# A change to a kernel

A Trainium2 kernel in raw Bass. Each change is traced through the code before it is run; then its result is given, and at the end why.

## The inputs

From the reference program:

~~~python
D_MODEL = 1024
BATCH = 1
SEQ = 256
DEPTH = 2
D_FF = 2816
MLA_HEADS = 4
MLA_Q_LORA = 384
MLA_KV_LORA = 256
MLA_NOPE = 128
MLA_ROPE = 64
MLA_V = 128
MLA_W = MLA_HEADS * MLA_V
MLSTM_HEADS = 4
MLSTM_DH = 128
MLSTM_W = MLSTM_HEADS * MLSTM_DH
MLSTM_CONV = 4
RET_HEADS = 4
RET_DH = 128
RET_W = RET_HEADS * RET_DH
N_BRANCH = 3
Q_BLOCK = 128
CHUNK = 128
ROPE_THETA = 10000.0
NORM_EPS = 1e-5
NEG_INF = -1e30
DN_ALPHA = (2 * DEPTH) ** 0.25
DN_BETA = (8 * DEPTH) ** -0.25
IN_SPLITS = (MLA_Q_LORA, MLA_KV_LORA, MLA_ROPE,
             MLSTM_W, MLSTM_W, MLSTM_W,
             MLSTM_HEADS, MLSTM_HEADS, MLSTM_W,
             RET_W, RET_W, RET_W, RET_W,
             N_BRANCH * D_MODEL)
IN_COLS = sum(IN_SPLITS)
kernel_name = 'hybrid_mla_mlstm_retention_macaron_deepnorm'
~~~

The reference program's inputs, by name, type and shape:

~~~text
x: float32 [1, 256, 1024]
positions: int32 [1, 256]
ffn1_w_gate: float32 [2, 1024, 2816]
ffn1_w_up: float32 [2, 1024, 2816]
ffn1_w_down: float32 [2, 2816, 1024]
ln1_g: float32 [2, 1024]
ln1_b: float32 [2, 1024]
w_in: float32 [2, 1024, 7880]
mla_q_norm_g: float32 [2, 384]
mla_w_uq: float32 [2, 384, 768]
mla_kv_norm_g: float32 [2, 256]
mla_w_ukv: float32 [2, 256, 1024]
mlstm_conv_w: float32 [2, 4, 1024]
mlstm_conv_b: float32 [2, 1024]
mlstm_gate_b: float32 [2, 8]
mlstm_norm_g: float32 [2, 512]
ret_norm_g: float32 [2, 512]
w_br_mla: float32 [2, 512, 1024]
w_br_mlstm: float32 [2, 512, 1024]
w_br_ret: float32 [2, 512, 1024]
gate_b: float32 [2, 3, 1024]
w_out: float32 [2, 1024, 1024]
ln2_g: float32 [2, 1024]
ln2_b: float32 [2, 1024]
ffn2_w_gate: float32 [2, 1024, 2816]
ffn2_w_up: float32 [2, 1024, 2816]
ffn2_w_down: float32 [2, 2816, 1024]
ln3_g: float32 [2, 1024]
ln3_b: float32 [2, 1024]
~~~

## The kernel

This version passes the check below. Parts that the changes do not touch are left out, as marked.

~~~python
from contextlib import ExitStack
import concourse.bass as bass
import numpy as np
from concourse import mybir
F32 = mybir.dt.float32
F32R = mybir.dt.float32r
I32 = mybir.dt.int32
ALU = mybir.AluOpType
ACT = mybir.ActivationFunctionType
AX = mybir.AxisListType
P = 128
DEPTH, SEQ, D_MODEL, D_FF = 2, 256, 1024, 2816
TT = SEQ // P
KC = D_MODEL // P
HEADS, DH = 4, 128
ROPE = 64
Q_LORA, KV_LORA = 384, 256
QC, VC = Q_LORA // P, KV_LORA // P
# ... lines 19 to 21 left out
MLA_SCALE = (DH + ROPE) ** -0.5
HEAD_SCALE = DH ** -0.5
# ... lines 24 to 27 left out
UNIT = 2048
RING = 5
# ... lines 30 to 37 left out
LINE = 64
C_MQ, C_MV, C_GATES, C_MO = 704, 1728, 2240, 2248
C_RQ, C_RK, C_RV, C_RG, C_GL = 2760, 3272, 3784, 4296, 4808
PARAM_SIZES = dict(ln_g=24, ln_b=24, q_g=QC, kv_g=VC, conv_w=CONV * 8, conv_b=8, ml_g=4, rt_g=4,
# ... lines 42 to 46 left out
CONST_SIZES = dict(ident=P, ones=P, mask=384, pmask=384, decay=HEADS * 384, sel=HEADS * P,
# ... lines 48 to 59 left out
def constants():
# ... lines 61 to 71 left out
    for h in range(HEADS):
# ... lines 73 to 78 left out
    for n, half in enumerate((DH // 2, ROPE // 2)):
# ... lines 80 to 85 left out
def build(nc, a):
    ctx = ExitStack()
    at = [nc.sbuf_base]
    def place(name, shape, dt, offset):
        return nc.alloc_sbuf_tensor_at(name, shape, dt, offset=offset)
    def sb(name, shape, dt=F32):
        nbytes = 4 * int(np.prod(shape[1:]))
        t = place(name, shape, dt, region(nbytes, LINE if nbytes >= 512 else 32))
        return t
    def region(nbytes, line=LINE):
        start = at[0] + line - 1 & -line
        at[0] = start + nbytes
        return start
    def sem(name):
        return ctx.enter_context(nc.semaphore(name))
    cst = sb("cst", [P, NCONST])
    par_all = sb("par_all", [P, DEPTH, NPAR])
    tables = sb("tables", [P, 4, SEQ])
    cos_r, sin_r, cos_m, sin_m = (tables[:, n, :] for n in range(4))
    r_raw = region(4 * RING * UNIT)
    raw, wlo = place("raw", [P, RING, UNIT], F32, r_raw), place("wlo", [P, RING, UNIT], F32R, r_raw)
    whi = sb("whi", [P, RING, UNIT], F32R)
# ... lines 108 to 113 stand in the diff
    rstd = sb("rstd", [P, TT])
    shift = sb("shift", [P, TT])
    mx = sb("mx", [P, HEADS, 2])
# ... lines 117 to 125 stand in the diff
    hhi = place("hhi", [P, 2 * SEQ], F32R, r_u2 + 4096)
    hlo = place("hlo", [P, 2 * SEQ], F32R, r_u2 + 6144)
    z = place("z", [P, TT, D_MODEL], F32, r_u2)
    hhi_last = place("hhi_last", [P, 2 * SEQ], F32R, r_u2 + 8192)
    hlo_last = place("hlo_last", [P, 2 * SEQ], F32R, r_u2 + 10240)
    gsum = place("gsum", [P, 2 * SEQ], F32, r_u2 + 12288)
    usum = place("usum", [P, 2 * SEQ], F32, r_u2 + 14336)
# ... lines 133 to 145 stand in the diff
    rows_all = place("rows_all", [P, 2 * SEQ], F32, r_rows + 3072)
    row_m = rows_all[0:HEADS, :]
    hst = place("hst", [P, 4, 4, 6], F32, r_rows)
    hmv = place("hmv", [P, 4, 4, 2], F32, r_rows + 384)
    hsd = place("hsd", [P, 4, 4], F32, r_rows + 512)
# ... lines 151 to 163 stand in the diff
    q_nope = place("q_nope", [P, HEADS, SEQ], F32, r_b + 1024)
# ... lines 165 to 171 stand in the diff
    ml_v = place("ml_v", [P, TT, HEADS, DH + 1], F32, r_mv)
    gate = place("gate", [P, 4, SEQ], F32, r_mv)
    rq = place("rq", [P, HEADS, SEQ], F32, r_rq)
    rk = place("rk", [P, HEADS, SEQ], F32, r_rk)
    pos_i = place("pos_i", [P, SEQ], I32, r_y)
    pos_f = place("pos_f", [P, SEQ], F32, r_y + 1024)
    ang = place("ang", [P, SEQ], F32, r_y + 2048)
    turns = place("turns", [P, SEQ], F32, r_y + 3072)
    whole = place("whole", [P, SEQ], F32, r_y + 4096)
    ps = ctx.enter_context(nc.psum_tensor("ps", [P, 8, 512], F32))
# ... lines 182 to 184 left out
    def par_col(l, name, n):
        o = PARAM_AT[name] + n
        return par_all[:, l, o:o + 1]
    ident, ones = C("ident"), C("ones")
    square_loaded, const_loaded = sem("square_loaded"), sem("const_loaded")
    x_loaded, out_stored = [sem(f"x_loaded{t}") for t in range(TT)], sem("out_stored")
    w_loaded = [sem(f"w_loaded{s}") for s in range(RING)]
    c2_loaded = sem("c2_loaded")
    w_hi, w_lo, w_used = sem("w_hi"), sem("w_lo"), sem("w_used")
# ... lines 194 to 213 left out
    rot_copied, rot_parts, rotated = sem("rot_copied"), sem("rot_parts"), sem("rotated")
# ... lines 215 to 217 left out
    mo_ready, rg_ready = sem("mo_ready"), sem("rg_ready")
    s_done, s_masked, s_max, s_negmax = sem("s_done"), sem("s_masked"), sem("s_max"), sem("s_negmax")
    s_exp, s_rsum, s_probs = sem("s_exp"), sem("s_rsum"), sem("s_probs")
    p_turned, p_copied, mla_done = sem("p_turned"), sem("p_copied"), sem("mla_done")
    f_pre, f_abs, f_exp, f_log = sem("f_pre"), sem("f_abs"), sem("f_exp"), sem("f_log")
    log_f, g_row_ready, a_row_ready, m_row_ready = sem("log_f"), sem("g_row"), sem("a_row"), sem("m_row")
    gm_row_ready, floor_ready, a_turned, a_copied = sem("gm_row"), sem("floor_row"), sem("a_turned"), sem("a_copied")
    bc_done, bc_copied, decay_arg, decay_ready = sem("bc_done"), sem("bc_copied"), sem("decay_arg"), sem("decay_ready")
    ml_scored, ml_probs, ml_summed = sem("ml_scored"), sem("ml_probs"), sem("ml_summed")
# ... lines 227 to 233 stand in the diff
    def done_no(n):
        return n + 1
    def load_no(n):
        own = [l * U_LAYER + MIX_BASE + 4 for l in range(DEPTH)]
        return n // RING + 1 - sum(c <= n and c % RING == n % RING for c in own)
    def w_low(n):
        return wlo[:, n % RING, 0:size_of(n)]
# ... lines 241 to 248 left out
    def tile_no(stage, t):
        return stage * TT + t + 1
    def half_no(stage, t, half):
        return (stage * TT + t) * 2 + half + 1
    MIX_SIZE = ([2048] * 4 + [KC * C2] + [2048] * 4 + [QC * 384] * 2 + [VC * 1024]
# ... lines 254 to 257 left out
    def flat(ap):
        return ap.rearrange("p a b -> p (a b)")
# ... lines 260 to 263 left out
    PROJ = ["c0", "c1", "c2", "qk0", "qk1", "qk2", "qk3", "qn0", "qr", "qn1", "kn0", "kn1", "v0", "v1",
            "rq0", "rq1", "rk0", "rk1", "rv0", "rv1", "mo0", "mo1", "rg0", "rg1"]
    SMALL = ["rms", "S0", "S1", "T0", "T1", "pv0", "S2", "S3", "pv1", "T2", "T3", "bc0"]
    BANK = {n: 4 + i % 4 for i, n in enumerate(PROJ)} | {n: i % 4 for i, n in enumerate(SMALL)}
# ... lines 268 to 274 left out
    def _(sp):
# ... lines 276 to 280 left out
        def load(n, src, shape):
            if n >= RING:
                sp.wait_ge(w_used, done_no(n - RING))
            sp.dma_start(raw[:, n % RING, 0:int(np.prod(shape))].rearrange("p (a b) -> p a b", a=shape[0]), src)\
              .then_inc(w_loaded[n % RING], 16)
        def chunks(src):
            return src.rearrange("(k p) n -> p k n", p=P)
        def load_in(l, m, lo, n):
            load(l * U_LAYER + MIX_BASE + m, chunks(a["w_in"][l, :, lo:lo + n]), (KC, n))
        def load_half(l, m, lo, half):
            rows = slice(half * D_MODEL // 2, (half + 1) * D_MODEL // 2)
            load(l * U_LAYER + MIX_BASE + m, chunks(a["w_in"][l, rows, lo:lo + 512]), (KC // 2, 512))
        def ffn(l, w):
            base = l * U_LAYER + FFN_BASE[w]
            wg, wu, wd = (a[f"ffn{w + 1}_w_{n}"] for n in ("gate", "up", "down"))
            def cols(src, f):
                return chunks(src[l, :, f * FB:(f + 1) * FB])
            def rows(f):
                return chunks(wd[l, f * FB:(f + 1) * FB, :])
            if l == w == 0:
                for n, src in enumerate((cols(wg, 0), cols(wu, 0))):
                    dst = raw[:, n, :].rearrange("p (a b) -> p a b", a=KC)
                    sp.dma_start(dst[:, 0:KC // 2, :], src[:, 0:KC // 2, :]).then_inc(half_loaded[n], 16)
                    sp.dma_start(dst[:, KC // 2:, :], src[:, KC // 2:, :]).then_inc(w_loaded[n], 16)
                    if n == 0:
                        load_x(1)
            else:
                load(base, cols(wg, 0), (KC, FB))
                load(base + 1, cols(wu, 0), (KC, FB))
            for j in range(1, NF):
                load(base + 3 * j - 1, cols(wg, j), (KC, FB))
                load(base + 3 * j, cols(wu, j), (KC, FB))
                load(base + 3 * j + 1, rows(j - 1), (2, D_MODEL))
            load(base + 3 * NF - 1, rows(NF - 1), (2, D_MODEL))
        def mixer(l):
# ... lines 316 to 322 left out
            dst = raw[:, n % RING, 0:KC * C2].rearrange("p (a b) -> p a b", a=KC)
            for c0, lo, width in ((0, 512, 192), (192, C_GATES, 32), (C2 - HEADS, C_GATES + HEADS, HEADS)):
                sp.dma_start(dst[:, :, c0:c0 + width], chunks(a["w_in"][l, :, lo:lo + width]))\
                  .then_inc(c2_loaded, 16)
            for i in range(4):
                load_in(l, 5 + i, C_MQ + 256 * i, 256)
            for i in range(2):
                load(m0 + 9 + i, chunks(a["mla_w_uq"][l, :, 384 * i:384 * i + 384]), (QC, 384))
# ... lines 331 to 337 stand in the diff
            for b in range(3):
                for h in range(2):
                    for i in range(2):
                        load_in(l, 22 + 6 * b + 3 * h + i, C_GL + b * D_MODEL + 512 * h + 256 * i, 256)
                    load(m0 + 24 + 6 * b + 3 * h, chunks(a["w_br"][l, b, :, 512 * h:512 * h + 512]), (HEADS, 512))
            for i in range(MIX_OUT):
# ... lines 344 to 349 left out
        for i, dst in enumerate((g_row, b_row)):
            sp.dma_start(dst[:, :], a["ln_rows"][DEPTH - 1, 2, i, :].partition_broadcast(P)).then_inc(rows_loaded, 16)
        for half in range(2 * TT):
            t, part = half // 2, slice(512 * (half % 2), 512 * (half % 2) + 512)
            sp.wait_ge(out_ready, half + 1)
            sp.dma_start(a["out"][0, t * P:(t + 1) * P, part], z[:, t, part]).then_inc(out_stored, 16)
        sp.wait_ge(out_stored, 2 * TT * 16)
    @block.gpsimd
    def _(pool):
# ... lines 359 to 365 left out
        for n in range(4):
# ... lines 367 to 369 left out
            pool.tensor_scalar(ang[:, :], pos_f[:, :], C("invf", 1, n // 2), None, ALU.mult).then_inc(angle_step, 1)
            pool.wait_ge(angle_step, s0 + 1)
            pool.tensor_scalar(turns[:, :], ang[:, :], 1 / TWO_PI, quarter, ALU.mult, ALU.add).then_inc(angle_step, 1)
# ... lines 373 to 375 left out
            pool.tensor_scalar(turns[:, :], turns[:, :], ROUND, None, ALU.subtract).then_inc(angle_step, 1)
            for i, part in enumerate((PI_A, PI_B, PI_C)):
                pool.wait_ge(angle_step, s0 + 4 + 2 * i)
                pool.tensor_scalar(whole[:, :], turns[:, :], part, None, ALU.mult).then_inc(angle_step, 1)
                pool.wait_ge(angle_step, s0 + 5 + 2 * i)
                pool.tensor_tensor(ang[:, :], ang[:, :], whole[:, :], ALU.subtract).then_inc(angle_step, 1)
# ... lines 382 to 386 left out
        for n in (1, 3):
            pool.tensor_scalar(tables[:, n, :], tables[:, n, :], C("sign", 1, n // 2), None,
                               ALU.mult).then_inc(sign_ready, 1)
    @block.scalar
    def _(act):
# ... lines 392 to 397 left out
        def ffn(l, w):
            base = l * U_LAYER + FFN_BASE[w]
            nth = nth_ffn(l, w)
            def tile_silu(t):
# ... lines 402 to 405 left out
                act.activation(silu[:, t * SEQ:(t + 1) * SEQ], ps[:, TILE_BANK[t], 0:SEQ], ACT.Silu).then_inc(tok_silu, 1)
# ... lines 407 to 411 left out
            def silu_of(j):
# ... lines 413 to 417 left out
                act.activation(silu[:, :], gsum[:, :], ACT.Silu).then_inc(silu_done, 1)
# ... lines 419 to 437 left out
        def scale_x(stage, t):
            act.wait_ge(rows_turned, half_no(stage, t, 1))
            tok = slice(t * P, (t + 1) * P)
            for k in range(4, KC):
                src = ps[:, 5, (k - 4) * P:(k - 3) * P]
                if stage == 0:
                    last = act.activation(xf[:, k, tok], src, ACT.Copy)
                else:
                    l, w = (stage - 1) // 3, (stage - 1) % 3
                    last = act.activation(xf[:, k, tok], src, ACT.Identity, bias=par_col(l, "ln_b", 8 * w + k),
                                          scale=par_col(l, "ln_g", 8 * w + k))
            last.then_inc(x_upper, 1)
        def layer_norm(l, w):
            turn = l * 3 + w
            act.activation(warm[:, :], C("eps", 1), ACT.Sqrt)
            for t in range(TT):
# ... lines 454 to 462 left out
        def mixer(l):
            m0 = l * U_LAYER + MIX_BASE
            def copy(dst, job, lo=0, n=512, func=ACT.Copy, src=slice(0, P)):
                return act.activation(dst, ps[src, BANK[job], lo:lo + n], func)
            def swap(job, half):
                copy(rot[:, :], job)
                for p0 in range(0, P, half):
                    p1 = p0 ^ half
                    last = copy(rot_sw[p0:p0 + half, :], job, src=slice(p1, p1 + half))
# ... lines 472 to 478 left out
            def pt_copy(h):
                act.wait_ge(p_turned, l * 4 + (h + 1))
                copy(pt[:, h % 2, :], f"T{h}", 0, 384).then_inc(p_copied, 1)
            def bc_copy(p):
                act.wait_ge(bc_done, l * 2 + (p + 1))
                copy(flat(bc[:, 2 * p:2 * p + 2, :]), f"bc{p}").then_inc(bc_copied, 1)
# ... lines 485 to 490 stand in the diff
                               bias=C("eps", 1)).then_inc(h_std, 1)
            hi(m0 + 2)
            hi(m0 + 3)
            if l == 0:
                act.wait_ge(sign_ready, 2)
                act.activation(tables[:, :, :], tables[:, :, :], ACT.Sin).then_inc(sin_ready, 1)
# ... lines 497 to 499 left out
            copy(flat(lat[:, 0:2, :]), "c0").then_inc(lat_copied, 1)
            hi(m0 + 6)
            act.wait_ge(w_used, done_no(m0 + 3))
            copy(flat(lat[:, 2:4, :]), "c1").then_inc(lat_copied, 1)
            hi(m0 + 7)
            act.wait_ge(w_used, done_no(m0 + 4))
            copy(lat[:, 4, :], "c2", 0, SEQ).then_inc(lat_copied, 1)
            for p0 in (0, ROPE):
                copy(rot[p0:p0 + ROPE, 0:SEQ], "c2", SEQ, SEQ, src=slice(0, ROPE))
            for i in range(4):
                p0, p1 = 32 * i, 32 * (1 - i % 2)
                last = copy(rot_sw[p0:p0 + 32, 0:SEQ], "c2", SEQ, SEQ, src=slice(p1, p1 + 32))
            last.then_inc(rot_copied, 1)
            act.activation(row_i[:, :], ps[ROPE:ROPE + HEADS, BANK["c2"], SEQ:], ACT.Identity,
                           bias=par_col(l, "i_b", 0)[ROPE:ROPE + HEADS, :])
            act.activation(row_f[:, :], ps[96:96 + HEADS, BANK["c2"], SEQ:], ACT.Identity,
                           bias=par_col(l, "f_b", 0)[96:96 + HEADS, :]).then_inc(f_pre, 1)
# ... lines 517 to 527 left out
            copy(flat(q_nope[:, 0:2, :]), "qn0").then_inc(q_copied, 1)
            act.wait_ge(w_used, done_no(m0 + 10))
            act.wait_ge(rotated, l * 6 + 1)
            swap("qr", 32).then_inc(rot_copied, 1)
            copy(flat(q_nope[:, 2:4, :]), "qn1").then_inc(q_copied, 1)
            hi(m0 + 13)
            act.wait_ge(k_done, l + 1)
            copy(flat(k_nope[:, 0:2, :]), "kn0").then_inc(k_copied, 1)
            copy(flat(k_nope[:, 2:4, :]), "kn1").then_inc(k_copied, 1)
            hi(m0 + 14)
            act.wait_ge(conv_tap, l * 32 + 16)
            act.activation(ml_qk[:, 0:4, :], ml_qk[:, 0:4, :], ACT.Silu).then_inc(qk_silu, 1)
# ... lines 540 to 545 left out
            act.activation(row_t[:, :], row_t[:, :], ACT.Ln, bias=C("one")[0:HEADS, :]).then_inc(f_log, 1)
            act.wait_ge(conv_tap, l * 32 + 32)
            act.activation(ml_qk[:, 4:8, :], ml_qk[:, 4:8, :], ACT.Silu).then_inc(qk_silu, 1)
# ... lines 549 to 555 left out
            swap("rq0", 64).then_inc(rot_copied, 1)
# ... lines 557 to 561 left out
            swap("rq1", 64).then_inc(rot_copied, 1)
# ... lines 563 to 569 left out
            swap("rk0", 64).then_inc(rot_copied, 1)
            decay(0)
            decay(1)
            hi(m0 + 19)
            act.wait_ge(w_used, done_no(m0 + 15))
            act.wait_ge(rotated, l * 6 + 5)
            swap("rk1", 64).then_inc(rot_copied, 1)
            hi(m0 + 20)
            bc_copy(1)
            hi(m0 + 21)
# ... lines 580 to 597 stand in the diff
                for h in range(2):
                    for i in range(3):
                        hi(m0 + 26 + 6 * b + 3 * h + i)
                        if i == 2:
                            continue
                        act.wait_ge(w_used, done_no(m0 + 22 + 6 * b + 3 * h + i))
                        act.wait_ge(branch_added, turn * 4 + (2 + i if h else 1))
                        if b == h == 0:
                            act.wait_ge(ml_summed, l * 4 + 4)
                        for c in range(2):
                            last = act.activation(gate[:, 2 * i + c, :], ps[:, GATE_BANK[i], c * SEQ:(c + 1) * SEQ],
                                                  ACT.Sigmoid, bias=par_col(l, "gate_b", KC * b + 4 * h + 2 * i + c))
# ... lines 610 to 612 left out
        def hi_half(n, half):
            part = slice(half * UNIT // 2, (half + 1) * UNIT // 2)
            act.wait_ge(w_loaded[n] if half else half_loaded[n], 16)
            act.activation(whi[:, n, part], raw[:, n, part], ACT.Copy).then_inc(w_hi if half else half_hi, 1)
# ... lines 617 to 634 left out
    def _(dve):
        def lo(n):
            dve.wait_ge(w_hi, done_no(n))
            dve.tensor_tensor(w_low(n), raw[:, n % RING, 0:size_of(n)], whi[:, n % RING, 0:size_of(n)].bitcast(F32),
                              ALU.subtract).then_inc(w_lo, 1)
        def ffn(l, w):
            base = l * U_LAYER + FFN_BASE[w]
            nth = nth_ffn(l, w)
            def tile_product(t):
# ... lines 644 to 648 left out
                part = slice(t * SEQ, (t + 1) * SEQ)
                dve.scalar_tensor_tensor(out=hid[:, part], in0=ps[:, TILE_BANK[t] + 1, 0:SEQ], scalar=0.5 / ALPHA,
                                         in1=silu[:, part], op0=ALU.mult, op1=ALU.mult).then_inc(tok_hid, 1)
            def tile_split():
# ... lines 653 to 655 left out
                dve.tensor_tensor(hlo[:, :], ps[:, FFN_UP + 1, :], hhi[:, :].bitcast(F32), ALU.subtract).then_inc(hid_lo, 1)
# ... lines 657 to 660 left out
            def product(j):
# ... lines 662 to 672 left out
                dve.scalar_tensor_tensor(out=hid[:, :], in0=up, scalar=0.5 / ALPHA, in1=silu[:, :],
                                         op0=ALU.mult, op1=ALU.mult).then_inc(prod_done, 1)
            def split(j):
# ... lines 676 to 681 left out
                dve.tensor_tensor(dst_lo[:, :], hid[:, :], dst_hi[:, :].bitcast(F32),
                                  ALU.subtract).then_inc(hid_lo, 1)
# ... lines 684 to 700 left out
        def split_x(stage, t, half):
            part, tok = slice(4 * half, 4 * half + 4), slice(t * P, (t + 1) * P)
            dve.tensor_copy(xhi[:, part, tok], xf[:, part, tok]).then_inc(x_hi, 1)
            dve.wait_ge(x_hi, half_no(stage, t, half))
            dve.tensor_tensor(xlo[:, part, tok], xf[:, part, tok], xhi[:, part, tok].bitcast(F32),
                              ALU.subtract).then_inc(x_ready, 1)
        def scale_x(stage, t):
            dve.wait_ge(rows_turned, half_no(stage, t, 0))
            tok = slice(t * P, (t + 1) * P)
            if stage == 0:
                last = dve.tensor_copy(xf[:, 0:4, tok], ps[:, 4, :].rearrange("p (k n) -> p k n", k=4))
            else:
                l, w = (stage - 1) // 3, (stage - 1) % 3
                for k in range(4):
                    last = dve.tensor_scalar(xf[:, k, tok], ps[:, 4, k * P:(k + 1) * P], par_col(l, "ln_g", 8 * w + k),
                                             par_col(l, "ln_b", 8 * w + k), ALU.mult, ALU.add)
# ... lines 717 to 719 left out
        def layer_norm(l, w):
# ... lines 721 to 728 left out
            def aggregate(t):
                dve.wait_ge(ln_stats, turn * 4 + (2 * t + 2))
                dve.bn_aggr(mv[:, t, :], flat(stats[:, t, :, :])).then_inc(ln_var, 1)
# ... lines 732 to 735 left out
            def store_rows(t):
                dve.wait_ge(rows_loaded, 32)
                dve.wait_ge(ln_var, tile_no(turn, t))
                for c in range(2):
                    if c:
                        invert(t)
                    part = slice(512 * c, 512 * c + 512)
                    dve.scalar_tensor_tensor(out=z[:, t, part], in0=ps[:, 2 * t + c, :], scalar=mv[:, t, 0:1],
                                             in1=g_row[:, part], op0=ALU.subtract, op1=ALU.mult).then_inc(rows_scaled, 1)
                for c in range(2):
                    part = slice(512 * c, 512 * c + 512)
                    dve.wait_ge(rows_scaled, 2 * t + c + 1)
                    dve.scalar_tensor_tensor(out=z[:, t, part], in0=z[:, t, part], scalar=rstd[:, t:t + 1],
                                             in1=b_row[:, part], op0=ALU.mult, op1=ALU.add).then_inc(out_ready, 1)
            def normalise(t):
                dve.scalar_tensor_tensor(out=shift[:, t:t + 1], in0=mv[:, t, 0:1], scalar=-1.0, in1=rstd[:, t:t + 1],
                                         op0=ALU.mult, op1=ALU.mult).then_inc(ln_shift, 1)
                dve.tensor_scalar(z[:, t, 0:512], ps[:, 2 * t, :], mv[:, t, 0:1], rstd[:, t:t + 1],
                                  ALU.subtract, ALU.mult).then_inc(rows_lo, 1)
# ... lines 755 to 777 left out
        def mixer(l):
            m0 = l * U_LAYER + MIX_BASE
            def stt(out, in0, scalar, op0, in1, op1):
                return dve.scalar_tensor_tensor(out=out, in0=in0, scalar=scalar, in1=in1, op0=op0, op1=op1)
            def rotate(r, dst, cos, sin, n=2):
# ... lines 783 to 786 left out
                dve.wait_ge(rot_copied, l * 6 + (r + 1))
                dve.tensor_tensor(wide(rot), wide(rot), factors[0], ALU.mult)
                dve.tensor_tensor(wide(rot_sw), wide(rot_sw), factors[1], ALU.mult).then_inc(rot_parts, 1)
                dve.wait_ge(rot_parts, l * 6 + (r + 1))
                if dst is None:
                    for i in range(2):
                        r_h = slice(ROPE * i, ROPE * i + ROPE)
                        last = dve.tensor_tensor(q_rope[r_h, i::2, :], wide(rot)[r_h], wide(rot_sw)[r_h], ALU.add)
                    last.then_inc(rotated, 1)
                else:
                    dve.tensor_tensor(dst, wide(rot), wide(rot_sw), ALU.add).then_inc(rotated, 1)
            def conv(i):
                dve.wait_ge(conv_copied, l * 4 + (i + 1))
                dve.wait_ge(conv_pad, l + 1)
                for n, tap in enumerate(range(CONV - 1, -1, -1)):
                    for c, j in enumerate((2 * i, 2 * i + 1)):
                        col = par_col(l, "conv_w", 8 * tap + j)
                        shifted = conv_in[:, j, tap:tap + SEQ]
                        if n == 0:
                            dve.tensor_scalar(ml_qk[:, j, :], shifted, col, par_col(l, "conv_b", j),
                                              ALU.mult, ALU.add).then_inc(conv_tap, 1)
                        else:
                            dve.wait_ge(conv_tap, l * 32 + (8 * i + 2 * (n - 1) + c + 1))
                            stt(ml_qk[:, j, :], shifted, col, ALU.mult, ml_qk[:, j, :], ALU.add).then_inc(conv_tap, 1)
            def scores(h):
# ... lines 812 to 814 left out
                stt(sc[:, h % 2, :], ps[:, BANK[f"S{h}"], 0:384], MLA_SCALE, ALU.mult, C("mask"),
# ... lines 816 to 821 left out
                dve.tensor_scalar(mx[:, h, :], mx[:, h, :], -1.0, None, ALU.mult).then_inc(s_negmax, 1)
            def probs(h):
# ... lines 824 to 826 left out
                for q, (c0, c1) in enumerate(((0, P), (P, 3 * P))):
                    last = dve.tensor_scalar(sc[:, h % 2, c0:c1], sc[:, h % 2, c0:c1], rinv[:, h, q:q + 1],
                                             None, ALU.mult)
                last.then_inc(s_probs, 1)
            def split_y(n, src):
                hi_p, lo_p = (flat(t[:, n // 2, 2 * (n % 2):2 * (n % 2) + 2, :]) for t in (yhi, ylo))
                dve.tensor_copy(hi_p, src).then_inc(y_hi, 1)
                dve.wait_ge(y_hi, l * 6 + (n + 1))
                dve.tensor_tensor(lo_p, src, hi_p.bitcast(F32), ALU.subtract).then_inc(y_lo, 1)
            def y_mla(p):
                dve.wait_ge(mla_done, l * 2 + (p + 1))
                split_y(p, ps[:, BANK[f"pv{p}"], :])
            def args(h):
# ... lines 840 to 845 left out
                stt(sc[:, h % 2, 0:SEQ], bc[:, h, :], a_col[:, 0, 0, h:h + 1], ALU.subtract,
                    C("pmask", SEQ), ALU.add)
                stt(sc[:, h % 2, SEQ:384], bc[:, h, P:SEQ], a_col[:, 0, 1, h:h + 1], ALU.subtract,
                    C("pmask", P, SEQ), ALU.add).then_inc(decay_arg, 1)
            def weigh(h):
                dve.wait_ge(ml_scored, l * 4 + (h + 1))
                dve.wait_ge(decay_ready, l * 4 + (h + 1))
                stt(sc[:, h % 2, :], ps[:, BANK[f"mS{h}"], 0:384], HEAD_SCALE, ALU.mult, sc[:, h % 2, :],
                    ALU.mult).then_inc(ml_probs, 1)
            def ml_scale(n):
                for i in range(2):
                    den = ps[:, BANK[f"mpv{2 * n + i}"], DH::SEQ]
                    dve.wait_ge(ml_summed, l * 4 + (2 * n + i + 1))
                    stt(hq[:, n, i, :], den, -1.0, ALU.mult, a_col[:, 1, :, 2 * n + i], ALU.max).then_inc(den_step, 1)
                for i in range(2):
                    den = ps[:, BANK[f"mpv{2 * n + i}"], DH::SEQ]
# ... lines 862 to 866 left out
                for i in range(2):
                    num = halves(ps[:, BANK[f"mpv{2 * n + i}"], :])[:, :, 0:DH]
                    dve.tensor_tensor(halves(hn[:, n, i * SEQ:(i + 1) * SEQ]), num,
                                      hq[:, n, i, :].unsqueeze(2).broadcast_to([P, TT, DH]), ALU.mult)\
                       .then_inc(h_scaled, 1)
            def head_rows(n, k):
                return hn[:, n, k * DH:(k + 1) * DH] if n < 2 else ps[:, BANK[f"rpv{n - 2}"], k * DH:(k + 1) * DH]
# ... lines 874 to 883 left out
                last.then_inc(h_var, 1)
            def head_invert(g):
                dve.wait_ge(h_std, l * 2 + (g + 1))
                dve.reciprocal(hsd[:, 2 * g:2 * g + 2, :], hsd[:, 2 * g:2 * g + 2, :]).then_inc(h_rstd, 1)
            def head_norm(n):
                dve.wait_ge(h_rstd, l * 2 + (n // 2 + 1))
# ... lines 890 to 909 stand in the diff
                    dve.wait_ge(rt_summed, l * 2 + 1)
                stt(pt[:, h % 2, :], ps[:, BANK[f"rS{h}"], 0:384], HEAD_SCALE, ALU.mult,
                    C("decay", 384, 384 * h), ALU.mult).then_inc(rt_probs, 1)
            dve.memset(conv_in[:, :, 0:CONV - 1], 0.0).then_inc(conv_pad, 1)
            for i in range(2):
                dve.memset(q_rope[ROPE * i:ROPE * i + ROPE, 1 - i::2, :], 0.0)
# ... lines 916 to 918 left out
            dve.memset(ml_v[:, :, :, DH:], 1.0).then_inc(ones_set, 1)
            dve.wait_ge(w_used, done_no(m0 + 1))
            for t in range(TT):
                dve.tensor_copy(ml_v[:, t, :, 0:DH], ps[:, BANK[f"mv{t}"], :].rearrange("p (h d) -> p h d", h=HEADS))\
                   .then_inc(v_copied, 1)
            lo(m0 + 5)
            for i in range(3):
                part = slice(2 * i, min(2 * i + 2, QC + VC))
                dve.wait_ge(lat_copied, l * 3 + (i + 1))
                dve.tensor_tensor(lat_sq[:, part, :], lat[:, part, :], lat[:, part, :],
                                  ALU.mult).then_inc(lat_squared, 1)
# ... lines 930 to 939 left out
            for c in range(QC + VC):
                g = par_col(l, "q_g", c) if c < QC else par_col(l, "kv_g", c - QC)
                last = stt(lat[:, c, :], lat[:, c, :], g, ALU.mult,
                           lat_rs[:, 0:SEQ] if c < QC else lat_rs[:, SEQ:], ALU.mult)
            last.then_inc(lat_scaled, 1)
            dve.wait_ge(lat_scaled, l + 1)
            dve.tensor_copy(lhi[:, :, :], lat[:, :, :]).then_inc(lat_hi, 1)
            dve.wait_ge(lat_hi, l + 1)
            dve.tensor_tensor(llo[:, :, :], lat[:, :, :], lhi[:, :, :].bitcast(F32), ALU.subtract).then_inc(lat_lo, 1)
# ... lines 949 to 958 left out
            for t in range(TT):
# ... lines 960 to 963 left out
            stt(row_t[:, :], row_f[:, :], -1.0, ALU.mult, row_f[:, :], ALU.max).then_inc(f_abs, 1)
# ... lines 965 to 971 left out
            stt(row_f[:, :], row_f[:, :], 0.0, ALU.min, row_t[:, :], ALU.subtract).then_inc(log_f, 1)
# ... lines 973 to 976 left out
            dve.tensor_tensor(row_i[:, :], row_i[:, :], row_t[:, :], ALU.subtract).then_inc(a_row_ready, 1)
# ... lines 978 to 991 left out
            dve.tensor_copy(a_col[:, :, :, :].rearrange("p c t h -> p (c t h)"),
                            ps[:, BANK["aT"], 0:2 * TT * HEADS]).then_inc(a_copied, 1)
# ... lines 994 to 1011 left out
            for t in range(TT):
# ... lines 1013 to 1029 left out
            for b in range(3):
                turn = l * 3 + b
                for h in range(2):
                    lo(m0 + 26 + 6 * b + 3 * h)
                    if b == h == 0:
                        head_invert(1)
                        head_norm(2)
# ... lines 1037 to 1044 stand in the diff
                        part = gate[:, 2 * c:2 * c + 2, :]
                        dst = merged[:, 4 * h + 2 * c:4 * h + 2 * c + 2, :]
                        if b == 0:
                            stt(dst, halves(ps[:, BRANCH_BANK[c], :]), 1.0 / ALPHA, ALU.mult, part, ALU.mult)\
                                .then_inc(branch_added, 1)
                        else:
                            stt(part, halves(ps[:, BRANCH_BANK[c], :]), 1.0 / ALPHA, ALU.mult, part, ALU.mult)\
                                .then_inc(gate_used, 1)
                    for c in range(2):
                        if b:
                            dst = merged[:, 4 * h + 2 * c:4 * h + 2 * c + 2, :]
                            dve.wait_ge(gate_used, l * 8 + (4 * b + 2 * h + c - 3))
                            dve.wait_ge(branch_added, turn * 4 + (2 * h + c - 2))
                            dve.tensor_tensor(dst, dst, gate[:, 2 * c:2 * c + 2, :], ALU.add).then_inc(branch_added, 1)
                    if b == 2:
                        for i in (2 * h, 2 * h + 1):
                            part = slice(2 * i, 2 * i + 2)
                            dve.wait_ge(branch_added, turn * 4 + (i + 2))
                            dve.tensor_copy(mhi[:, part, :], merged[:, part, :]).then_inc(m_hi, 1)
                            dve.wait_ge(m_hi, l * 4 + (i + 1))
                            dve.tensor_tensor(mlo[:, part, :], merged[:, part, :], mhi[:, part, :].bitcast(F32),
                                              ALU.subtract).then_inc(m_lo, 1)
# ... lines 1067 to 1069 left out
        def lo_half(n, half):
            part = slice(half * UNIT // 2, (half + 1) * UNIT // 2)
# ... lines 1072 to 1075 left out
            dve.tensor_tensor(w_low(n)[:, part], raw[:, n, part], whi[:, n, part].bitcast(F32),
                              ALU.subtract).then_inc(w_lo if half else half_lo, 1)
# ... lines 1078 to 1098 left out
    def _(pe):
# ... lines 1100 to 1105 left out
        def turn_rows(stage, t):
# ... lines 1107 to 1112 left out
            for k in range(KC):
# ... lines 1114 to 1137 left out
        def two_chunks(bank, n, width=256, n_k=KC, xh=x_h, xl=x_l):
            for c in range(2):
                last = features(ps[:, bank, c * SEQ:(c + 1) * SEQ], n, width, slice(c * P, (c + 1) * P), xh, xl, n_k)
            return last
        def tile_columns(out, n, kk, x_kk, t, start, stop):
            wh, wl = slot(n, out.shape[1])
            tok = slice(t * P, (t + 1) * P)
# ... lines 1145 to 1150 left out
        def paired(bank, n):
            wh, wl = slot(n, FB)
            cols = slice((bank % 2) * P, (bank % 2 + 1) * P)
            for kk in range(KC):
                if kk:
                    pe.matmul(ps[:, bank, 0:SEQ], wl[:, kk, cols], xhi[:, kk, :], start=False, stop=False)
                last = pe.matmul(ps[:, bank, :], wh[:, kk, cols], xpair[:, kk, :, :],
                                 start=kk == 0, stop=kk == KC - 1)
# ... lines 1159 to 1161 left out
        def tokens(k, bank, kk, t_hi, t_lo, start, stop):
            wh, wl = slot(k, D_MODEL)
            cols = slice(512 * (bank % 2), 512 * (bank % 2) + 512)
# ... lines 1165 to 1168 left out
        def chunks_of(t_hi, t_lo):
            def pick(kk, t):
                part = slice(kk * SEQ + t * P, kk * SEQ + (t + 1) * P)
                return t_hi[:, part], t_lo[:, part]
# ... lines 1173 to 1278 left out
        def mixer(l):
            m0 = l * U_LAYER + MIX_BASE
            stage = l * 3 + 1
            def project(m, job):
                pe.wait_ge(w_lo, done_no(m0 + m))
                two_chunks(BANK[job], m0 + m).then_inc(w_used, 1)
            def values_half(m, jobs, half):
                pe.wait_ge(w_lo, done_no(m0 + m))
                for t, job in enumerate(jobs):
                    for kk in range(KC // 2):
                        last = tile_columns(ps[:, BANK[job], :], m0 + m, kk, half * KC // 2 + kk, t,
                                            half == kk == 0, half == 1 and kk == KC // 2 - 1)
                last.then_inc(w_used, 1)
# ... lines 1292 to 1300 left out
            def mla_turn(h):
                pe.wait_ge(s_probs, l * 4 + (h + 1))
                for src in range(3):
                    last = pe.transpose(ps[:, BANK[f"T{h}"], src * P:(src + 1) * P],
                                        sc[:, h % 2, src * P:(src + 1) * P], ident)
                last.then_inc(p_turned, 1)
            def values(out, v, h, probs):
                cols = slice(h * DH, (h + 1) * DH)
# ... lines 1309 to 1319 left out
            def ret_values(p):
                for i in range(2):
                    pe.wait_ge(rt_probs, l * 4 + (2 * p + i + 1))
                    outs = [ps[:, BANK[f"rpv{p}"], (2 * i + t) * DH:(2 * i + t + 1) * DH] for t in range(TT)]
                    cols = slice((2 * p + i) * DH, (2 * p + i + 1) * DH)
                    last = token_values(outs, pt[:, i, :], [rv[:, t, cols] for t in range(TT)])
                last.then_inc(rt_summed, 1)
            def key_scores(job, q, k, h):
                out = ps[:, BANK[job], :]
# ... lines 1329 to 1334 left out
            def ml_values(h):
                outs = [ps[:, BANK[f"mpv{h}"], t * SEQ:t * SEQ + DH + 1] for t in range(TT)]
                pe.wait_ge(ml_probs, l * 4 + (h + 1))
                token_values(outs, sc[:, h % 2, :], [ml_v[:, t, h, :] for t in range(TT)]).then_inc(ml_summed, 1)
# ... lines 1339 to 1344 left out
            def head_turn(n):
                pe.wait_ge(h_ready, l * 4 + (n + 1))
                for k in range(4):
                    last = pe.transpose(ps[:, BANK[f"hT{n}"], k * P:(k + 1) * P], hn[:, n, k * DH:(k + 1) * DH], ident)
                last.then_inc(h_turned, 1)
# ... lines 1350 to 1364 left out
            project(2, "c0")
            project(3, "c1")
            pe.wait_ge(w_lo, done_no(m0 + 4))
            pe.wait_ge(v_copied, l * 6 + 1)
            features(ps[:, BANK["c2"], 0:SEQ], m0 + 4, C2, slice(0, P), x_h, x_l, KC)
            last = features(ps[0:C2 - P, BANK["c2"], SEQ:], m0 + 4, C2, slice(P, C2), x_h, x_l, KC)
            last.then_inc(w_used, 1)
            pe.wait_ge(v_copied, l * 6 + 2)
            project(5, "qk0")
            pe.wait_ge(lat_added, l * 3 + 3)
            pe.matmul(ps[:, BANK["rms"], 0:SEQ], ones, lat_sq[:, 0, :], start=True, stop=True)
            pe.matmul(ps[:, BANK["rms"], SEQ:], ones, lat_sq[:, QC, :], start=True, stop=True).then_inc(lat_summed, 1)
            pe.wait_ge(lat_copied, l * 3 + 1)
            project(6, "qk1")
            pe.wait_ge(lat_copied, l * 3 + 2)
            project(7, "qk2")
            pe.wait_ge(f_pre, l + 1)
            project(8, "qk3")
            pe.wait_ge(lat_lo, l + 1)
            q_h, q_l = latent(0)
            for i in range(2):
# ... lines 1386 to 1391 left out
                two_chunks(BANK[f"qn{i}"], k, 384, QC, q_h, q_l)
                features(ps[:, BANK["qr"], i * SEQ:(i + 1) * SEQ], k, 384, slice(2 * P, 3 * P), q_h, q_l, QC)\
                    .then_inc(w_used, 1)
            k = m0 + 11
            k_h, k_l = latent(QC)
            pe.wait_ge(w_lo, done_no(k))
            for i in range(2):
# ... lines 1399 to 1402 left out
                for c in range(2):
                    last = features(ps[:, BANK[f"kn{i}"], c * SEQ:(c + 1) * SEQ], k, 1024,
                                    slice(256 * (2 * i + c), 256 * (2 * i + c) + P), k_h, k_l, VC)
            last.then_inc(k_done, 1)
            wv = [t.rearrange("p k (h n) -> p k h n", n=256) for t in slot(k, 1024)]
            for t in range(TT):
                if t == 0:
                    pe.wait_ge(rot_copied, l * 6 + 2)
                else:
                    pe.wait_ge(q_copied, l * 2 + 2)
                tok = slice(t * P, (t + 1) * P)
                for kk in range(VC):
                    last = tile3(ps[:, BANK[f"v{t}"], :], lhi[:, QC + kk, tok], llo[:, QC + kk, tok],
                                 wv[0][:, kk, :, P:256], wv[1][:, kk, :, P:256], kk == 0, kk == VC - 1)
# ... lines 1417 to 1421 left out
            project(12, "rq0")
# ... lines 1423 to 1426 left out
            project(13, "rq1")
# ... lines 1428 to 1434 left out
            project(14, "rk0")
            pe.wait_ge(y_lo, l * 6 + 1)
# ... lines 1437 to 1439 left out
            for c, rows in enumerate((row_i, row_m[:, SEQ:])):
                for t in range(TT):
                    pos = (c * TT + t) * HEADS
                    last = pe.matmul(ps[:, BANK["aT"], pos:pos + HEADS], rows[:, t * P:(t + 1) * P],
                                     ident[0:HEADS, 0:HEADS], start=True, stop=True)
# ... lines 1445 to 1450 left out
            project(15, "rk1")
# ... lines 1452 to 1458 left out
            pe.wait_ge(rot_copied, l * 6 + 4)
            values_half(16, ("rv0", "rv1"), 0)
            pe.wait_ge(ones_set, l + 1)
            pe.wait_ge(bc_copied, l * 2 + 1)
            ml_values(0)
            pe.wait_ge(y_lo, l * 6 + 2)
            ml_values(1)
            spread(1)
            values_half(17, ("rv0", "rv1"), 1)
# ... lines 1468 to 1475 stand in the diff
            ml_values(3)
# ... lines 1477 to 1493 stand in the diff
                    for i in range(2):
                        k = m0 + 22 + 6 * b + 3 * h + i
                        pe.wait_ge(w_lo, done_no(k))
                        pe.wait_ge(gates_ready, turn * 4 + (2 + i if h else 1))
                        if b == h == 0:
                            pe.wait_ge(mo_ready, l * 2 + i + 1)
# ... lines 1500 to 1509 left out
                    else:
                        pe.wait_ge(branch_added, turn * 4 + 1)
                        pe.wait_ge(rg_ready, l * 2 + 2)
                        pe.wait_ge(y_lo, l * 6 + (2 * b + 2))
                    for c in range(4):
                        last = features(ps[:, BRANCH_BANK[c // 2], (c % 2) * SEQ:(c % 2 + 1) * SEQ], k, 512,
                                        slice(c * P, (c + 1) * P), lambda kk: yhi[:, b, kk, :],
                                        lambda kk: ylo[:, b, kk, :], HEADS)
                    last.then_inc(w_used, 1)
            def merged_chunks(i):
                def pick(kk, t):
                    return mhi[:, 2 * i + kk, t * P:(t + 1) * P], mlo[:, 2 * i + kk, t * P:(t + 1) * P]
                return pick
            for i in range(MIX_OUT):
# ... lines 1524 to 1526 left out
                if i == 0:
                    for t in range(TT):
# ... lines 1529 to 1544 left out
def lay_out(inputs):
# ... lines 1546 to 1549 left out
    uq = np.asarray(inputs["mla_w_uq"]).reshape(DEPTH, Q_LORA, 2, 2, DH + ROPE)
    a["mla_w_uq"] = np.concatenate([uq[..., :DH].reshape(DEPTH, Q_LORA, 2, 2 * DH),
                                    uq[..., DH:].reshape(DEPTH, Q_LORA, 2, 2 * ROPE)], axis=3)\
# ... lines 1553 to 1557 left out
    def rows_as_column(v, row):
        out = np.zeros((DEPTH, P, 1), np.float32)
        out[:, row:row + HEADS, 0] = v
        return out
    gate_b = np.asarray(inputs["mlstm_gate_b"])
    parts = dict(
# ... lines 1564 to 1568 left out
        ml_g=columns(inputs["mlstm_norm_g"]), rt_g=columns(inputs["ret_norm_g"]),
        gate_b=columns(np.asarray(inputs["gate_b"]).reshape(DEPTH, -1)),
        i_b=rows_as_column(gate_b[:, :HEADS], ROPE), f_b=rows_as_column(gate_b[:, HEADS:], 96))
# ... lines 1572 to 1586 left out
~~~

## The check

Each version is built for the chip and then run in the instruction-level simulator with its race detector on. The run must end, and the outputs must be finite and agree with the reference within bounds. A version can fail by a data race, a semaphore race, a deadlock, NaN or inf, wrong values, a read of memory that it has not written, or a refusal by the build. The simulator fills memory that was never written with NaN and refuses most reads of bytes that still belong to an earlier tile.

## Change 1, to the kernel above

~~~diff
--- before.py
+++ after.py
@@ -108,6 +108,8 @@
     xpair = sb("xpair", [P, KC, 2, SEQ], F32R)
     xhi, xlo = xpair[:, :, 0, :], xpair[:, :, 1, :]
     xf = sb("xf", [P, KC, SEQ])
+    r_rows, r_y, r_b, r_qk, r_rq, r_rk = (region(n) for n in (5120, 24576 + LINE, 15360, 8192, 4096, 4096))
+    r_u2, r_mv = region(22656), region(4 * TT * HEADS * (DH + 1))
     stats = sb("stats", [P, TT, 2, 6])
     mv = sb("mv", [P, TT, 2])
     std = sb("std", [P, TT])
@@ -117,9 +119,7 @@
     rowsum = sb("rowsum", [P, HEADS, 2])
     rinv = sb("rinv", [P, HEADS, 2])
     a_col = sb("a_col", [P, 2, TT, HEADS])
-    pause, warm = sb("pause", [P, 1]), sb("warm", [P, 1])
-    r_u2, r_rows, r_y, r_b = region(22656), region(5120), region(24576), region(15360)
-    r_qk, r_mv, r_rq, r_rk = region(8192), region(4 * TT * HEADS * (DH + 1)), region(4096), region(4096)
+    warm = sb("warm", [P, 1])
     assert at[0] <= nc.sbuf_top, (at[0], nc.sbuf_top)
     silu = place("silu", [P, 2 * SEQ], F32, r_u2)
     hid = place("hid", [P, 2 * SEQ], F32, r_u2 + 2048)
@@ -133,13 +133,12 @@
     PADW = SEQ + CONV - 1
     conv_in = place("conv_in", [P, 8, PADW], F32, r_u2)
     rv = place("rv", [P, TT, HEADS * DH], F32, r_u2)
-    rg = place("rg", [P, HEADS, SEQ], F32, r_u2 + 4096)
+    rg = place("rg", [P, HEADS, TT, DH], F32, r_u2 + 4096)
     rot = place("rot", [P, 2 * SEQ], F32, r_u2 + 8320)
     rot_sw = place("rot_sw", [P, 2 * SEQ], F32, r_u2 + 10368)
     bc = place("bc", [P, HEADS, SEQ], F32, r_u2 + 12416)
     sc = place("sc", [P, 2, 384], F32, r_u2 + 16512)
     pt = place("pt", [P, 2, 384], F32, r_u2 + 19584)
-    hy = place("hy", [P, 2, 2 * SEQ], F32, r_u2 + 16512)
     row_i = place("row_i", [HEADS, SEQ], F32, r_rows)
     row_f = place("row_f", [HEADS, SEQ], F32, r_rows + 1024)
     row_t = place("row_t", [HEADS, SEQ], F32, r_rows + 2048)
@@ -151,13 +150,13 @@
     hq = place("hq", [P, 2, 2, TT], F32, r_rows + 576)
     lat = place("lat", [P, QC + VC, SEQ], F32, r_y)
     lat_sq = place("lat_sq", [P, QC + VC, SEQ], F32, r_y + 5120)
-    lhi = place("lhi", [P, QC + VC, SEQ], F32R, r_y + 10240)
-    llo = place("llo", [P, QC + VC, SEQ], F32R, r_y + 15360)
-    yhi = place("yhi", [P, 3, HEADS, SEQ], F32R, r_y)
-    ylo = place("ylo", [P, 3, HEADS, SEQ], F32R, r_y + 12288)
+    lhi = place("lhi", [P, QC + VC, SEQ], F32R, r_y + LINE + 10240)
+    llo = place("llo", [P, QC + VC, SEQ], F32R, r_y + LINE + 15360)
+    yhi = place("yhi", [P, 3, HEADS, SEQ], F32R, r_y + LINE)
+    ylo = place("ylo", [P, 3, HEADS, SEQ], F32R, r_y + LINE + 12288)
     mhi = place("mhi", [P, KC, SEQ], F32R, r_y)
     mlo = place("mlo", [P, KC, SEQ], F32R, r_y + 12288)
-    q_rope = place("q_rope", [P, HEADS, SEQ], F32, r_y + 20480)
+    q_rope = place("q_rope", [P, HEADS, SEQ], F32, r_y + LINE + 20480)
     g_row = place("g_row", [P, D_MODEL], F32, r_y)
     b_row = place("b_row", [P, D_MODEL], F32, r_y + 4096)
     k_rope = place("k_rope", [P, SEQ], F32, r_b)
@@ -165,7 +164,7 @@
     k_nope = place("k_nope", [P, HEADS, SEQ], F32, r_b + 7168)
     v_mla = place("v_mla", [P, TT, HEADS * DH], F32, r_b + 11264)
     hn = place("hn", [P, 4, 2 * SEQ], F32, r_b)
-    mo = place("mo", [P, HEADS, SEQ], F32, r_b + 8192)
+    mo = place("mo", [P, HEADS, TT, DH], F32, r_b + 8192)
     lat_rs = place("lat_rs", [P, 2 * SEQ], F32, r_b + 13312)
     ml_qk = place("ml_qk", [P, 8, SEQ], F32, r_qk)
     merged = place("merged", [P, KC, SEQ], F32, r_qk)
@@ -227,7 +226,7 @@
     ones_set, den_step, den_inv, h_scaled = sem("ones_set"), sem("den_step"), sem("den_inv"), sem("h_scaled")
     rt_scored, rt_probs, rt_summed = sem("rt_scored"), sem("rt_probs"), sem("rt_summed")
     h_stats, h_var, h_std, h_rstd = sem("h_stats"), sem("h_var"), sem("h_std"), sem("h_rstd")
-    h_ready, h_turned, h_gated = sem("h_ready"), sem("h_turned"), sem("h_gated")
+    h_normed, h_ready, h_turned = sem("h_normed"), sem("h_ready"), sem("h_turned")
     y_hi, y_lo = sem("y_hi"), sem("y_lo")
     gates_ready, gate_used = sem("gates_ready"), sem("gate_used")
     branch_added, m_hi, m_lo = sem("branch_added"), sem("m_hi"), sem("m_lo")
@@ -331,7 +330,7 @@
             load(m0 + 11, chunks(a["mla_w_ukv"][l, :, :]), (VC, 1024))
             for m, c in ((12, C_RQ), (14, C_RK), (16, C_RV), (18, C_MO), (20, C_RG)):
                 for i in range(2):
-                    if c == C_RV:
+                    if c in (C_RV, C_MO, C_RG):
                         load_half(l, m + i, c, i)
                     else:
                         load_in(l, m + i, c + 256 * i, 256)
@@ -485,6 +484,8 @@
             def decay(h):
                 act.wait_ge(decay_arg, l * 4 + (h + 1))
                 act.activation(sc[:, h % 2, :], sc[:, h % 2, :], ACT.Exp, scale=-1.0).then_inc(decay_ready, 1)
+            def gates(dst, t, job, func):
+                return act.activation(dst[:, :, t, :], ps[:, BANK[job], :].rearrange("p (h d) -> p h d", h=HEADS), func)
             def head_std(g):
                 act.wait_ge(h_var, l * 4 + (2 * g + 2))
                 act.activation(hsd[:, 2 * g:2 * g + 2, :], hmv[:, 2 * g:2 * g + 2, :, 1], ACT.Sqrt,
@@ -580,18 +581,16 @@
             decay(2)
             decay(3)
             hi(m0 + 22)
-            act.wait_ge(w_used, done_no(m0 + 18))
-            copy(flat(mo[:, 0:2, :]), "mo0", func=ACT.Sigmoid).then_inc(mo_ready, 1)
             hi(m0 + 23)
             act.wait_ge(w_used, done_no(m0 + 19))
-            copy(flat(mo[:, 2:4, :]), "mo1", func=ACT.Sigmoid).then_inc(mo_ready, 1)
+            for t in range(TT):
+                gates(mo, t, f"mo{t}", ACT.Sigmoid).then_inc(mo_ready, 1)
             head_std(0)
             hi(m0 + 24)
-            act.wait_ge(w_used, done_no(m0 + 20))
-            copy(flat(rg[:, 0:2, :]), "rg0", func=ACT.Silu).then_inc(rg_ready, 1)
             hi(m0 + 25)
             act.wait_ge(w_used, done_no(m0 + 21))
-            copy(flat(rg[:, 2:4, :]), "rg1", func=ACT.Silu).then_inc(rg_ready, 1)
+            for t in range(TT):
+                gates(rg, t, f"rg{t}", ACT.Silu).then_inc(rg_ready, 1)
             head_std(1)
             for b in range(3):
                 turn = l * 3 + b
@@ -890,20 +889,25 @@
                 for k in range(4):
                     last = dve.tensor_scalar(hn[:, n, k * DH:(k + 1) * DH], head_rows(n, k), hmv[:, n, k, 0:1],
                                              hsd[:, n, k:k + 1], ALU.subtract, ALU.mult)
-                last.then_inc(h_ready, 1)
-            def gate_out(n):
-                p = n % 2
+                last.then_inc(h_normed, 1)
+                dve.wait_ge(mo_ready if n < 2 else rg_ready, l * 2 + 2)
+                dve.wait_ge(h_normed, l * 4 + (n + 1))
+                gates = (mo if n < 2 else rg)[:, 2 * (n % 2):2 * (n % 2) + 2, :, :].rearrange("p h t d -> p (h t d)")
+                dve.tensor_tensor(hn[:, n, :], hn[:, n, :], gates, ALU.mult).then_inc(h_ready, 1)
+            def gain_out(n):
                 dve.wait_ge(h_turned, l * 4 + (n + 1))
-                dve.wait_ge(mo_ready if n < 2 else rg_ready, l * 2 + (p + 1))
-                if n >= 2:
-                    dve.wait_ge(y_lo, l * 6 + (n + 1))
                 for i in range(2):
-                    part = slice(i * SEQ, (i + 1) * SEQ)
-                    last = stt(hy[:, p, part], ps[:, BANK[f"hT{n}"], part], par_col(l, "ml_g" if n < 2 else "rt_g", 2 * p + i),
-                               ALU.mult, (mo if n < 2 else rg)[:, 2 * p + i, :], ALU.mult)
-                last.then_inc(h_gated, 1)
-                dve.wait_ge(h_gated, l * 4 + (n + 1))
-                split_y(n + 2, hy[:, p, :])
+                    hd = 2 * (n % 2) + i
+                    src, g = ps[:, BANK[f"hT{n}"], i * SEQ:(i + 1) * SEQ], par_col(l, "ml_g" if n < 2 else "rt_g", hd)
+                    last = dve.tensor_scalar(yhi[:, 1 + n // 2, hd, :], src, g, None, ALU.mult)
+                last.then_inc(y_hi, 1)
+                dve.wait_ge(y_hi, l * 6 + (n + 3))
+                for i in range(2):
+                    hd = 2 * (n % 2) + i
+                    src, g = ps[:, BANK[f"hT{n}"], i * SEQ:(i + 1) * SEQ], par_col(l, "ml_g" if n < 2 else "rt_g", hd)
+                    last = stt(ylo[:, 1 + n // 2, hd, :], src, g, ALU.mult, yhi[:, 1 + n // 2, hd, :].bitcast(F32),
+                               ALU.subtract)
+                last.then_inc(y_lo, 1)
             def ret_probs(h):
                 dve.wait_ge(rt_scored, l * 4 + (h + 1))
                 if h >= 2:
@@ -1037,8 +1041,8 @@
                         head_norm(3)
                     lo(m0 + 27 + 6 * b + 3 * h)
                     if b == 0:
-                        gate_out(2 * h)
-                        gate_out(2 * h + 1)
+                        gain_out(2 * h)
+                        gain_out(2 * h + 1)
                     dve.wait_ge(w_used, done_no(m0 + 24 + 6 * b + 3 * h))
                     dve.wait_ge(gates_ready, turn * 4 + (2 * h + 3))
                     for c in range(2):
@@ -1468,8 +1472,8 @@
             ml_scores(2)
             pe.wait_ge(bc_copied, l * 2 + 2)
             ml_scores(3)
-            pe.wait_ge(rot_copied, l * 6 + 5)
-            project(18, "mo0")
+            pe.wait_ge(rot_copied, l * 6 + 6)
+            values_half(18, ("mo0", "mo1"), 0)
             pe.wait_ge(h_scaled, l * 4 + 1)
             ml_values(2)
             pe.wait_ge(h_scaled, l * 4 + 2)
@@ -1477,17 +1481,16 @@
             pe.wait_ge(rotated, l * 6 + 6)
             ret_scores(0)
             ret_scores(1)
-            pe.wait_ge(rot_copied, l * 6 + 6)
-            project(19, "mo1")
+            values_half(19, ("mo0", "mo1"), 1)
             pe.wait_ge(h_scaled, l * 4 + 3)
             pe.wait_ge(v_copied, l * 6 + 6)
             ret_values(0)
             ret_scores(2)
             ret_scores(3)
-            project(20, "rg0")
+            values_half(20, ("rg0", "rg1"), 0)
             pe.wait_ge(h_scaled, l * 4 + 4)
             ret_values(1)
-            project(21, "rg1")
+            values_half(21, ("rg0", "rg1"), 1)
             for b in range(3):
                 turn = l * 3 + b
                 for h in range(2):
~~~

### Trace

1. Hunks in order.
 - The regions are reordered and placed before `stats`. `r_y` grows to 24576 + 64 bytes and `pause` goes.
 - `rg` and `mo` become `[P, HEADS, TT, DH]`, and `hy` goes.
 - `lhi`, `llo`, `yhi`, `ylo` and `q_rope` move up by `LINE` (64). `mhi`, `mlo`, `lat`, `lat_sq`, `g_row` and `b_row` stay at their old offsets.
 - `h_gated` goes and `h_normed` comes.
 - The mo and rg weights load by `load_half`.
 - ACT gains `gates`. Its waits on weights 18 and 20 go.
 - `head_norm` multiplies by the gates. `gate_out` becomes `gain_out`, which writes `yhi` and `ylo` straight from the hT banks.
 - PE uses `values_half` for 18 to 21. It waits for `rot_copied` 6 before 18.

2. Space. Region sizes 5120, 24640, 15360, 8192, 4096, 4096 and 22656 are all multiples of 64. `r_mv` is 4*2*4*129 = 4128, a multiple of 32 only. Before, `r_rq` followed it and took 32 bytes of padding; now the small `stats` follows at line 32. The growth is 64, less that 32 and less the 32 of `pause`, so about nothing. The total cannot be formed from the printed lines, and the growth gives no reason for the assert to fire.

3. PSUM banks for the new projections. `PROJ` indices: rk0 16, rk1 17, rv0 18, rv1 19, mo0 20, mo1 21, rg0 22, rg1 23. The banks are 4, 5, 6, 7, 4, 5, 6, 7. `values_half(18, ("mo0", "mo1"), 0)` now writes banks 4 and 5 at once. Could rk1 in bank 5 still be unread? `pe.wait_ge(rot_copied, l * 6 + 6)` counts the rk1 swap, so both are drained. For rg in banks 6 and 7, `pe.wait_ge(v_copied, l * 6 + 6)` stands before `values_half(20, ...)`, so rv is copied out.

4. Does the later `rot_copied` wait close a cycle? ACT needs `w_used` for 15 and `rotated` 5 for `swap("rk1", 64)`. PE issued project 15 earlier, and DVE's rotations do not need 18. ACT then reaches `hi(m0 + 23)`, whose slot needs weight 18 used; PE reaches 18 without any `mo_ready`. No cycle shows.

5. Accumulation over halves. `start` is `half == kk == 0` and `stop` is half 1 with kk = 3. Weight 18 opens each bank and 19 closes it. Between them PE runs `ml_values` and `ret_scores`, whose jobs' bank entries are among lines left out. ACT reads the mo banks only after `done_no(m0 + 19)`, and the rg banks after `done_no(m0 + 21)`. Weight shape is (4, 512) = 2048 = `UNIT`, and the tile's `out.shape[1]` is 512. These agree.

6. Gate layout. `gates` writes `dst[:, :, t, :]` from a bank viewed as `(h d)`, tokens on partitions. Row block k = 2i + t of `hn[:, n, ...]` holds head 2(n%2)+i, tile t, as `ret_values` writes `(2 * i + t) * DH`. The flattened `p (h t d)` has the same order. Multiplying by the gate before the transpose and by the per-feature gain after it is algebraically the old product. The heads fit: n = 3 takes heads 2 and 3.

7. Semaphores of `head_norm`. `h_normed` rises once per n, and the wait is l*4 + n + 1. `h_ready` still rises once per n. It waits for `mo_ready` or `rg_ready` at l*2 + 2. On ACT both mo gates precede `head_std(0)` and both rg gates precede `head_std(1)`, and DVE already waits for `h_std` there. No deadlock.

8. `gain_out`. `y_hi` rises once per n, waited at l*6 + n + 3, the same numbering as `split_y(n + 2)`. Then `ylo` is the fp32 product less `yhi`. One PSUM input, one SBUF input and a pointer scalar are legal for the Vector engine. `hy` shared bytes with `sc` and `pt`; its removal takes only its own waits, `y_lo` and `h_gated`.

9. The shifted buffers in `r_y`, byte ranges relative to `r_y`.
 - `lat` 0..5120, `lat_sq` 5120..10240, `lhi` 10304..15424, `llo` 15424..20544, `q_rope` 20544..24640.
 - `yhi` 64..12352: branch 0 at 64..4160, branch 1 at 4160..8256, branch 2 at 8256..12352.
 - `ylo` 12352..24640: branch 2 at 20544..24640.
 - `mhi` 0..8192. `mlo` 12288..20480.
 All shifted buffers fit in 24640. `lhi`, `llo`, `q_rope`, `yhi` and `ylo` keep their places relative to each other.

10. Do the unshifted `mhi` and `mlo` still miss the live branch 2? `mhi` ends at 8192, below 8256. `mlo` ends at 20480, below 20544. But `mlo` starts at 12288, while branch 2 of `yhi` ends at 12352. So 64 bytes are shared: `mlo[:, 0, 0:16]` is `yhi[:, 2, 3, 240:256]`, on all 128 partitions. Before the change `yhi` ended exactly at 12288.

11. Are those bytes live? At b = 2, h = 0, DVE runs, for i = 0, `dve.tensor_tensor(mlo[:, part, :], ...)` with part 0..2. It follows `branch_added` and `m_hi`, so PE's h = 0 branch matmuls are over. At h = 1 PE runs `features(...)` with `lambda kk: yhi[:, b, kk, :]`, b = 2, kk up to 3, all 256 columns. It reads the shared bytes once more. Nothing rewrites `yhi` in between.

12. Is the read ordered against the write? For h = 1 PE's branch weight is m0 + 39. DVE's `lo(m0 + 27 + 6 * b + 3 * h)` at b = 2, h = 0 is m0 + 39 and comes before the `mlo` write, so `w_lo` does not order the write first. The gates at h = 1 wait for `branch_added` at turn*4 + 2 and + 3, raised before `mhi` and `mlo`. In the other direction, DVE's h = 0 work waits only for weight m0 + 36. The waits special to h = 1 in lines 1500 to 1509 are left out. Printed waits order neither side. `m_lo` serves the later output product. If an unseen wait did put the write first, on a chip PE would read `mlo` values in place of y, a wrong product.

13. Other reads of `r_y`: `g_row` and `b_row` lie at 0..8192, where branch 2 of `yhi` does not reach; their load waits are partly left out. `merged` lies in `r_qk`, untouched.

14. Weighing. Layout, banks, counts and the gate algebra hold. The fault is the 64-byte overlap of `mlo` with branch 2 of `yhi`: DVE writes it between PE's two reads, already in layer 0, with no ordering semaphore in the printed lines. The forecast is a data race reported in layer 0.

Verdict before the run: it fails with a data race (chance of passing: 4 in 100).

### Result

The version failed with a data race.

~~~text
RaceCondition: Single-core race (core 0)
READ(yhi_96) without proper synchronization with prior op WRITE(mlo_99) which is DVE instruction #399, but this READ is only synchronized with DVE instructions through #395.
Prior Instruction I-2685 : DVE TensorTensor wait:S[m_hi]>=1 out=[dt.float32r@mlo_99_set:[[2048, 128], [1, 512]]] in=[dt.float32@merged_111_set:[[2048, 128], [1, 512]], dt.float32@mhi_98_set:[[2048, 128], [1, 512]]] op=AluOpType.subtract  update:S[m_lo]++1
Current Instruction I-7157 :  PE Matmult out=[dt.float32@ps_set+3072:[[4096, 128], [1, 256]]] in=[dt.float32r@yhi_96_set+2816:[[3072, 128], [1, 256]], dt.float32r@whi_54_set+5632:[[10240, 128], [1, 128]]] start_tensor_calc=False stop_tensor_calc=False tile_size=(128, 128) tile_position=(0, 0) 
~~~

## Trying a fix

Steps 10 to 12 hold. `yhi_96+2816` is 2*1024 + 3*256, branch 2, head 3; the PE Matmult reads its 256 columns. The prior write is DVE #399, `mlo_99` columns 0..511, after `m_hi`>=1; PE is synchronized only through #395. `mlo` needs the `LINE` shift that its neighbours got.

~~~diff
--- before.py
+++ after.py
@@ -156,5 +156,5 @@
     ylo = place("ylo", [P, 3, HEADS, SEQ], F32R, r_y + LINE + 12288)
     mhi = place("mhi", [P, KC, SEQ], F32R, r_y)
-    mlo = place("mlo", [P, KC, SEQ], F32R, r_y + 12288)
+    mlo = place("mlo", [P, KC, SEQ], F32R, r_y + LINE + 12288)
     q_rope = place("q_rope", [P, HEADS, SEQ], F32, r_y + LINE + 20480)
     g_row = place("g_row", [P, D_MODEL], F32, r_y)
~~~

`mlo` then covers 12352..20544 of `r_y`: it starts where `yhi` branch 2 ends and ends where `ylo` branch 2 starts, so it lies over `ylo` branches 0 and 1 only, as before the change. `mhi` ends at 8192, below 8256, and can stay. The region total does not move, and `mlo` keeps its old place relative to `lhi`, `llo` and `q_rope`. The risk left is a fault in layer 1 or in the values that the race hid. Chance of passing: 90 in 100.

The patched version passed the check.

The run confirms that shifting `mlo` clears the race and that no second fault shows in the simulator; the patched version was not run on a chip. The patch cures the fault by removing the overlap, adds no wait and gives up no part of the change. The forecast's "over `ylo` branches 0 and 1 only" holds among the y buffers: `mlo` also covers `llo` and part of `lhi`, as before. A `w_used` wait for m0 + 39 before the write would also order it; that was not run, and whether it could deadlock rests partly on lines left out.

## Why change 1 failed

The rule comes from the message: a read must be synchronised with the prior write to its bytes. In the passing kernel `yhi` ended at 12288, exactly where `mlo` began. That protected the same instructions, which no wait ordered then either.

A chip could be harmed too: the Trainium skill's architecture overview calls unsynchronised access by two engines to the same memory a real hazard, and PE could multiply `mlo` bytes as y. Not run on a chip.

The trace in hindsight. The verdict was right. Step 10 decided it, with "64 bytes are shared", and steps 11 and 12 found the DVE write before PE's h = 1 reads with no printed order. Steps 10 to 12 hold.

Step 12 left open the waits in left-out lines; the message settles that they do not order the pair. Step 3's bank order, step 5's accumulation and step 13's row buffers rested partly on left-out lines, and the patched version, which keeps them, passed the check.

To carry over. When some aliases of a hand-placed region are shifted and others are not, write out every alias's start and end again, and for each new overlap find the waits that order the last accesses of each buffer before the next write of the other. Here a shift of one `LINE` made two exactly abutting buffers share 64 bytes.
